# A change to a kernel

A Trainium2 kernel in raw Bass. Each change is traced through the code before it is run; then its result is given, and at the end why.

## The inputs

From the reference program:

~~~python
D_MODEL = 1024
BATCH = 1
SEQ = 256
DEPTH = 4
DEC_BATCH = 8
DEC_SEQ = 16
PAST_LEN = 128
CHUNK = 64
N_META = 16
N_MIXERS = 3
N_A = (DEPTH + N_MIXERS - 1) // N_MIXERS
N_B = (DEPTH + N_MIXERS - 2) // N_MIXERS
N_C = DEPTH // N_MIXERS
N_HEADS = 16
N_KV_HEADS = 4
HEAD_DIM = D_MODEL // N_HEADS
GROUP = N_HEADS // N_KV_HEADS
IDX_HEADS = 8
IDX_DIM = 64
TOP_K_MAX = 256
Q_BLOCK = 128
NEG_INF = -1e30
N_BUCKETS = 32
MAX_DISTANCE = 128
D_RNN = D_MODEL
LRU_BLOCKS = 4
LRU_BLOCK = D_RNN // LRU_BLOCKS
CONV_B = 4
LRU_C = 8.0
CONV_C = 3
D_FF = -(-8 * D_MODEL // (3 * 256)) * 256
RMS_EPS = 1e-6
kernel_name = "hybrid_dsa_rglru_shortconv_stream_step"
~~~

The reference program's inputs, by name, type and shape:

~~~text
x_prompt: float32 [1, 256, 1024]
x_sample: float32 [8, 16, 1024]
cache_k: float32 [2, 8, 128, 4, 64]
cache_v: float32 [2, 8, 128, 4, 64]
cache_kidx: float32 [2, 8, 128, 64]
state_h: float32 [1, 8, 1024]
state_conv_b: float32 [1, 8, 3, 1024]
state_conv_c: float32 [1, 8, 2, 1024]
meta_tokens: float32 [16, 1024]
rel_bias: float32 [32, 16]
norm_mix: float32 [4, 1024]
norm_ffn: float32 [4, 1024]
norm_final: float32 [1024]
a_wq: float32 [2, 1024, 1024]
a_wk: float32 [2, 1024, 256]
a_wv: float32 [2, 1024, 256]
a_wo: float32 [2, 1024, 1024]
a_wiq: float32 [2, 1024, 512]
a_wik: float32 [2, 1024, 64]
a_wiw: float32 [2, 1024, 8]
b_wy: float32 [1, 1024, 1024]
b_by: float32 [1, 1024]
b_wx: float32 [1, 1024, 1024]
b_bx: float32 [1, 1024]
b_conv_w: float32 [1, 4, 1024]
b_conv_b: float32 [1, 1024]
b_wr: float32 [1, 4, 256, 256]
b_br: float32 [1, 1024]
b_wi: float32 [1, 4, 256, 256]
b_bi: float32 [1, 1024]
b_lam: float32 [1, 1024]
b_wo: float32 [1, 1024, 1024]
b_bo: float32 [1, 1024]
c_win: float32 [1, 1024, 3072]
c_conv_w: float32 [1, 3, 1024]
c_wo: float32 [1, 1024, 1024]
f_wg: float32 [4, 1024, 2816]
f_wu: float32 [4, 1024, 2816]
f_wd: float32 [4, 2816, 1024]
~~~

## The kernel

This version passes the check below. Parts that the changes do not touch are left out, as marked.

~~~python
from contextlib import ExitStack
import numpy as np
import concourse.bass as bass
from concourse import mybir
F32 = mybir.dt.float32
F32R = mybir.dt.float32r
BF16 = mybir.dt.bfloat16
ALU = mybir.AluOpType
ACT = mybir.ActivationFunctionType
D = 1024
CH = D // 128
META, SEQ = 16, 256
NP_TOK = META + SEQ
NB, NQ, PAST = 8, 16, 128
T = NP_TOK + NB * NQ
S0 = NP_TOK
# ... lines 17 to 22 left out
KEYS_S = PAST + NQ
# ... lines 24 to 46 left out
    return k, sum(1 for kd, _ in REC[:k] if kd != "g")
WARM_UP, TAIL_BUSY = 17, 5
# ... lines 49 to 51 left out
C_ID, C_DUP, C_D16, C_BSEL = 0, 128, 256, 272
NCONST = 280
# ... lines 54 to 79 left out
ITEMS = [[it for g in GROUPS[a] for it in g] for a in range(2)]
# ... lines 81 to 89 left out
def turn_uses(a):
    at, k = [], 0
    for its in GROUPS[a]:
        kind, _, what = its[0]
# ... lines 94 to 111 left out
SLOT_COL = (0, 256, 128, 384)
# ... lines 113 to 148 left out
def program(nc, w_all, x_t, params, consts, rel_t, st_b, st_h, st_c, ck_t, cki_t, cv,
            y_t, k_t, v_t, ki_t, h_o, cb_o, cc_o):
    ctx = ExitStack()
    with ctx:
# ... lines 153 to 171 left out
        def sem(name):
            return ctx.enter_context(nc.semaphore(name))
# ... lines 174 to 182 left out
        gate_s, up_s, silu_s, hid_s = (sb(n, [128, T]) for n in ("gate_s", "up_s", "silu_s", "hid_s"))
        rsq = cursor[0]
        v_p = at("v_p", [128, 2, 12, 32], F32, rsq)
        sq, sqsum, std, rstd = (sb(n, [128, T]) for n in ("sq", "sqsum", "std", "rstd"))
        par = sb("par", [128, NPAR, CH])
        par2 = sb("par2", [128, 5, CH])
        cst = sb("cst", [128, NCONST])
        ones = sb("ones", [128, 128])
# ... lines 191 to 200 left out
        kiw = sb("kiw", [128, T])
        mask = [sb("mask_a", [128, KEYS_A], BF16), sb("mask_b", [128, KEYS_B], BF16),
                sb("mask_s", [128, KEYS_S + PAD_S], BF16)]
        fin = sb("fin", [128, 8])
# ... lines 205 to 211 left out
        ident = cst[:, C_ID:C_ID + 128]
        bm = [at("bm0", [128, NP_TOK], F32, rsq), at("bm1", [128, NP_TOK], F32, rsq + 1088), sb("bm2", [128, NP_TOK])]
        few = [sb(f"few{n}", [128, 128]) for n in range(2)]
        R = Region(rh, hbytes)
# ... lines 216 to 228 left out
        ki_s = R.sb("ki_s", [128, NB, KEYS_S])
        R = Region(rb, buf_bytes)
# ... lines 231 to 233 left out
        kiz = R.sb("kiz", [128, 2, NP_TOK])
        NR = 4
# ... lines 236 to 244 left out
        R = Region(rtemp, 4 * T * 4)
        NL = 5
# ... lines 247 to 251 left out
        yg = at("yg", [128, CH, T], F32, ra)
        R = Region(rh, hbytes)
# ... lines 254 to 262 left out
        R = Region(rh, hbytes)
# ... lines 264 to 268 left out
        bank = [ctx.enter_context(nc.psum_tensor(f"bank{n}", [128, 512], F32)) for n in range(8)]
# ... lines 270 to 274 left out
        evacuated = sem("evacuated")
# ... lines 276 to 279 left out
        ss_done = sem("ss_done")
# ... lines 281 to 296 left out
        step = sem("step")
        y_out = sem("y_out")
# ... lines 299 to 319 left out
        xc_fed = sem("xc_fed")
        gate_out = sem("gate_out")
        th_ready, decays = sem("th_ready"), sem("decays")
        q_ready, sqrt_ready = sem("q_ready"), sem("sqrt_ready")
        h0_ready, xs_ready = sem("h0_ready"), sem("xs_ready")
        tail, yh_ready, hy_hi = sem("tail"), sem("yh_ready"), sem("hy_hi")
        hist = sem("hist")
# ... lines 327 to 333 stand in the diff
            kind, _, what = item
            return (KEYS_A, KEYS_B)[what[0]] if kind == "prompt" else KEYS_S if kind == "sample" else META
        def turned(item):
            kind, _, what = item
            if kind == "prompt":
                return [META, META + 128] if what[0] else [META]
            return [0]
# ... lines 341 to 356 left out
        def aff(i, k, c):
            return c if i is None else i * k + c
        C0 = [0, 0, 0, META]
# ... lines 360 to 377 left out
        def out_views(a, g, dst):
# ... lines 379 to 382 left out
            if kind == "prompt":
                c = META + 128 * what[0]
                return [(ps[:, 0:512].rearrange("p (r q) -> p r q", r=4), dst[:, h, c:c + 128])]
            if kind == "sample":
                c = S0 + NQ * what
                return [(ps[rows[gi], :].rearrange("p (b1 b2 g r q) -> p g r b2 b1 q", b1=2, b2=2, g=2, r=4)[:, gi, :, b2],
                         dst[rows[gi], h, c:c + 64].rearrange("p r (b2 b1 q) -> p r b2 b1 q", b2=2, b1=2)[:, :, b2])
# ... lines 390 to 397 left out
        def _(sp):
# ... lines 399 to 411 left out
            for dst, src in ((cst, consts), (stb, st_b), (sth, st_h), (stc, st_c)):
                sp.dma_start(dst[:], src).then_inc(in_small, 16)
# ... lines 414 to 434 left out
            for m in (0, 4):
                sp.wait_ge(y_ready, m + 2)
                sp.dma_start(y_t[:, m:m + 2, :], yg[:, m:m + 2, META:T]).then_inc(y_out, 16)
            sp.wait_ge(y_out, 16 * 4)
        @block.gpsimd
        def _(pool):
            pool.memset(ones[:], 1.0).then_inc(pool_set, 1)
# ... lines 442 to 448 left out
            def load_core(a):
                pool.dma_start(bias_p[:], bass.AP(scratch.tensor, offset=RELW - 1 - (REL - META - 128) - (NP_TOK - 1),
                                                  ap=[[1, 128], [RELW, HEADS], [1, NP_TOK]])).then_inc(in_bias, 16)
                for pr in range(2):
                    pool.dma_start(bias_s[:, pr, :], bass.AP(scratch.tensor, offset=8 * pr * RELW + RELW - 1 - (REL - PAST) - (KEYS_S - 1),
                                   ap=[[RELW, 8], [1, NQ], [1, KEYS_S]])).then_inc(in_bias, 16)
                    pool.dma_start(bias_m[:, pr, :], bass.AP(scratch.tensor, offset=8 * pr * RELW + RELW - 1 - REL - (META - 1),
                                   ap=[[RELW, 8], [1, NQ], [1, META]])).then_inc(in_bias, 16)
                pool.dma_start(v_c[:], cv[a]).then_inc(in_bias, 16)
            def load_keys(a):
                pool.dma_start(ki_s[0:64, :, 0:PAST], cki_t[a]).then_inc(in_cache, 16)
                pool.dma_start(ki_s[64:128, :, 0:PAST], cki_t[a]).then_inc(in_cache, 16)
                for pr in range(2):
                    pool.dma_start(k_s[:, :, pr, 0:PAST], ck_t[a][:, pr]).then_inc(in_cache, 16)
            def squares(n, m, tile):
                if tile is not None:
                    pool.wait_ge(evacuated, tile + 1)
                if m == 0:
                    pool.wait_ge(ss_done, n)
                    pool.tensor_tensor(sqsum[:], x[:, m, :], x[:, m, :], ALU.mult).then_inc(acc_ready, 1)
                else:
# ... lines 470 to 472 left out
                    pool.tensor_tensor(sqsum[:], sqsum[:], sq[:], ALU.add).then_inc(acc_ready, 1)
# ... lines 474 to 476 left out
            def rows_of_core(a):
# ... lines 478 to 480 left out
                def biased(j):
# ... lines 482 to 486 left out
                    pool.tensor_tensor(bm[j % 3][:, 0:keys], backwards(bias_p[:, 4 * (2 * gp + gi) + r, 0:keys]), mask[t][:, 0:keys],
                                       ALU.add).then_inc(biased_ready, 1)
                def few_keys(n):
                    kind, gp, _ = ITEMS[a][n]
# ... lines 491 to 505 left out
            def recurrent(l):
# ... lines 507 to 511 left out
                def tap(m):
# ... lines 513 to 516 left out
                    pool.tensor_scalar(cv1[:, m % 2, 0:n], xe[:, m, 0:n], par[:, P_CW, m:m + 1], par[:, P_CB, m:m + 1],
                                       ALU.mult, ALU.add).then_inc(tap_ready, 1)
# ... lines 519 to 539 left out
                pool.tensor_copy(h_last, qq[:, :, S0 - 1:T:NQ].rearrange("p c e -> p e c")).then_inc(hist, 1)
# ... lines 541 to 551 left out
            for c, n, b in runs:
                pool.tensor_copy(rel_row[:, RELW - c - n:RELW - c], rel_sb[:, b:b + 1].to_broadcast([16, n])).then_inc(pool_set, 1)
# ... lines 554 to 557 left out
            pool.wait_ge(ss_done, 1)
            for v in lg:
                pool.memset(v[:], 0.0).then_inc(zeroed, 1)
            for l in range(DEPTH):
                if l in LAYER_OF_A:
# ... lines 563 to 572 left out
                    pool.dma_start(ki_t[a], kiw[0:64, :]).then_inc(out_sem, 16)
                    pool.wait_ge(evacuated, TILE0[l] + 9)
                    for gi in range(2):
                        rows = slice(64 * gi, 64 * gi + 64)
                        pool.dma_start(k_t[a][rows, :, 0:NP_TOK], kz[rows, gi, :, :]).then_inc(out_sem, 16)
                    for pr in range(2):
                        pool.dma_start(k_t[a][:, pr, NP_TOK:T].rearrange("p (b q) -> p b q", b=NB),
                                       k_s[:, :, pr, PAST:KEYS_S]).then_inc(out_sem, 16)
# ... lines 581 to 583 left out
                    recurrent(l)
                if l == 2:
                    pool.wait_ge(conv_ready, 3 * CH)
                    pool.tensor_copy(hist_c[:], histories(ce, CC_P, CC_S, 2, 1 + NB)).then_inc(hist, 1)
                    pool.wait_ge(hist, 3)
                    pool.dma_start(cc_o, hist_c[:]).then_inc(out_sem, 16)
                for m in range(CH):
# ... lines 591 to 596 stand in the diff
        def _(pe):
            def unit(i, u, k, blocks, rhs, c0, ps, first, last, fed_from=None, cols=128, done=True, half=None, after=None):
                s = u % RING
                if i is None and u == 0:
                    pe.wait_ge(first_lo, 1)
                else:
                    pe.wait_ge(lo_ready, aff(i, k, u + 1))
                hi, lo = rhs
                out = ps[0:cols, 0:T - c0]
                for n, (b, kc) in enumerate(blocks):
                    if i is None and u == 0 and b == 4:
                        pe.wait_ge(lo_ready, 1)
                    if fed_from is not None:
# ... lines 610 to 613 left out
                    mm = pe.matmul(out, wl, hi[:, kc, c0:T], start=False, stop=(last and n == len(blocks) - 1))
                    if done and n == len(blocks) - 1:
                        mm.then_inc(unit_used, 1)
                    elif half is not None and n == len(blocks) - 1:
                        mm.then_inc(half, 1)
                    if after is not None:
                        after(n)
            def bank_free(i, k, tile):
                if tile >= 4:
                    pe.wait_ge(evacuated, aff(i, k, tile - 3))
            full = [(b, b) for b in range(8)]
            def sum_squares(n):
# ... lines 626 to 629 left out
                pe.matmul(bank[4][:, 0:T], ones[:], sqsum[:], start=True, stop=True).then_inc(ss_done, 1)
            def project(l, u0, t0, n4, rhs, c0, fed_from, norm=None):
                if norm is not None:
# ... lines 633 to 653 left out
            def attention(l, a):
# ... lines 655 to 664 left out
                    sum_squares(2 * l)
                proj(1)
                proj(2, after=lambda n: sum_squares(2 * l) if not a and n == 2 else None)
                if not a:
                    proj(3)
                pe.wait_ge(evacuated, t0 + 1)
# ... lines 671 to 677 stand in the diff
                proj(3 if a else 4)
                pe.wait_ge(aux_ready, 3 * a + 2)
                pe.matmul(bank[5][:, 64:72], w_exp[:], cst[:, C_BSEL:C_BSEL + 8], start=True, stop=True).then_inc(aux_done, 1)
                if a:
                    proj(4)
                def score_bank(r):
# ... lines 684 to 687 left out
                def score(k):
                    if k < 0:
                        return
                    if k < 4:
                        pe.wait_ge(evacuated, t0 + 2 + k)
                        ps = score_bank(k)
                        pe.matmul(ps[:, 0:2 * KEYS_A], qi_t[:, k, 0:128], kiz[:, :, 0:KEYS_A],
                                  start=True, stop=True).then_inc(sc_done, 1)
                    elif k < 12:
                        ps, h = score_bank(k), k - 4
                        pe.matmul(ps[:, 0:KEYS_B], qi_t[:, h // 2, 128:256], kiz[:, h % 2, :],
                                  start=True, stop=True).then_inc(sc_done, 1)
                    elif k % 2 == 0 and k < 28:
# ... lines 701 to 705 left out
                        pe.matmul(ps[:, 0:KEYS_S], qi_blk[:, b, :], ki_s[:, b, :], start=True, stop=True).then_inc(sc_done, 1)
                    elif k % 2 and 15 <= k < 31:
# ... lines 708 to 711 left out
                        pe.matmul(bank[4][:, 0:KEYS_S], w_blk[:, b, :], relu_s[b % 2][:], start=(b == 0),
                                  stop=(b == NB - 1)).then_inc(wsum_done, 1)
                def values_by_token():
                    pe.wait_ge(evacuated, t0 + 9)
                    pe.wait_ge(relu_done, 20 * (a + 1))
                    pe.wait_ge(v_spread, 2 * (a + 1))
                    for n in range(5):
                        for ch in range(2):
                            col = 256 * (n % 2) + 128 * ch
                            if n < 2:
                                src = v_f[:, ch, META + 128 * n:META + 128 * n + 128]
                            else:
                                src = v_p[:, ch, 4 * (n - 2):4 * (n - 2) + 4, :].rearrange("p b k -> p (b k)")
                            mm = pe.transpose(bank[5 + n // 2][:, col:col + 128], src, ident)
                    mm.then_inc(vt_done, 1)
# ... lines 727 to 734 left out
                def dense(k, b):
# ... lines 736 to 738 left out
                    if k < 4:
                        j, kc, ends, (hi, lo) = 13 + k, b, (0, 7), inp
                        if b == 0:
                            pe.wait_ge(evacuated, t0 + j - (1 if k >= 2 else 3))
                    else:
# ... lines 744 to 746 left out
                        if b % 4 == 0:
                            pe.wait_ge(evacuated, t0 + j - 1)
# ... lines 749 to 752 left out
                    mm = pe.matmul(out, wl, hi[:, kc, c0:T], start=False, stop=(kc == ends[1]))
                    if b == 7:
                        mm.then_inc(unit_used, 1)
                    elif k >= 4 and b == 3:
                        mm.then_inc(half_done, 1)
                def logits(n):
                    kind, gp, what = ITEMS[a][n]
                    keys = width(ITEMS[a][n])
                    if n < 2:
                        pe.wait_ge(evacuated, t0 + 12 + n)
# ... lines 763 to 765 left out
                    if kind == "prompt":
                        t, gi, r = what
                        pe.wait_ge(evacuated, t0 + 9 + 4 * gp + r + 1)
                        mm = pe.matmul(ps, q_t[:, 4 * gp + r, 128 * t:128 * t + 128], kz[:, gi, gp, 0:keys], start=True, stop=True)
                    elif kind == "sample":
                        b = what
                        pe.wait_ge(masks, 3 * a + 3)
                        pe.wait_ge(evacuated, t0 + 9 + 4 * gp + 4)
                        pe.matmul(ps, sel_b[:, b, :], mask[2][:, 0:KEYS_S], start=True, stop=False)
                        mm = pe.matmul(ps, q_blk[:, gp, b, :], k_s[:, b, gp, :], start=False, stop=True)
                    else:
                        for gi in range(2):
                            mm = pe.matmul(ps, q_blk[:, gp, NB, :], kz[:, gi, gp, 0:META], start=(gi == 0), stop=(gi == 1))
                    mm.then_inc(lg_done, 1)
                def turn(n):
# ... lines 781 to 790 left out
                    for i, c in enumerate(turned(ITEMS[a][n])):
                        mm = pe.transpose(ps[:, 128 * (h + i):128 * (h + i) + 128], lg[n % NL][:, c:c + 128], ident)
                    if s == 3:
                        f = fours(a, g)
                        pe.wait_ge(few_ready, 4 * FB[a] + 4 * f + 4)
                        mm = pe.transpose(ps[:, 256:384], few[f % 2][:], ident)
                    if ends:
                        mm.then_inc(tr_done, 1)
                def values(g):
# ... lines 800 to 806 left out
                    if kind == "prompt":
# ... lines 808 to 814 left out
                        for s in range(4):
                            gi, c = s % 2, col + 128 * (s // 2)
                            v = 64 * (2 * gp + gi)
                            mm = pe.matmul(ps[64 * gi:64 * gi + 64, c:c + 128], v_meta[:, s, v:v + 64], few_turned(a, g),
                                           start=False, stop=(s >= 2))
                    elif kind == "sample":
# ... lines 821 to 825 left out
                        mm = pe.matmul(ps[:], v_tok[:, 2 + what // 4, 128 * gp:128 * gp + 128], few_t[:], start=False, stop=True)
                    else:
                        mm = pe.matmul(ps[:, 0:128], v_meta[0:META, 0, 128 * gp:128 * gp + 128], p[0:META, 0, 0:128],
                                       start=True, stop=True)
                    mm.then_inc(pv_done, 1)
                for n in range(N_IT[a] + LAG_PV + 1):
# ... lines 832 to 837 left out
                    for g, e in enumerate(LAST[a]):
# ... lines 839 to 842 left out
                for m in range(8):
                    j, u = 25 + m, u0 + 21 + m // 2
                    pe.wait_ge(evacuated, t0 + (j - 1 if m < 2 else j - 3))
                    unit(None, u, 0, [(4 * (m % 2) + b, 4 + b) for b in range(4)], (b_hi, b_lo), c0, bank[(t0 + j) % 4],
                         True, True, done=(m % 2 == 1), half=(first_done if m % 2 == 0 else None))
            def recurrent(l):
                u0, t0, f = UNIT0[l], TILE0[l], FED[l]
                for k, (kind, m) in enumerate(REC):
                    if kind == "g":
# ... lines 852 to 859 left out
                        continue
# ... lines 861 to 865 left out
                for part in range(2):
                    for m in range(CH):
                        if part == 0 and m == 0:
                            pe.wait_ge(gate_out, 4 * 4)
                        if part == 0 and m >= 4:
                            pe.wait_ge(evacuated, t0 + 9 + m)
# ... lines 872 to 879 left out
            for _ in range(WARM_UP):
                pe.matmul(bank[7][:, 0:128], ones[:], ones[:], start=True, stop=True)
            attention(0, 0)
            ffn(0)
            recurrent(1)
            ffn(1)
            conv(2)
# ... lines 887 to 905 stand in the diff
            act.dma_start(x[:, 1, :], x_t[:, 1, :]).then_inc(in_second, 16)
            act.dma_start(x[:, 4:6, :], x_t[:, 4:6, :]).then_inc(in_x[2], 16)
            def split(i, k, u):
                if i is None and u >= NU:
                    return
                s = u % RING
# ... lines 912 to 914 left out
                nc.scalar.activation(w_hi[:, s, :], raw[:, s, :], ACT.Copy).then_inc(hi_ready, 1)
            def normed(n, m, tile, dst, g):
                if tile is not None:
                    act.wait_ge(evacuated, tile + 1)
                nc.scalar.activation(dst[:, m, :], x[:, m, :], ACT.Copy, scale=par[:, g, m:m + 1]).then_inc(xhi, 1)
            tables = [-1]
            def table(func):
                tables[0] += 1
                nc.scalar.activation(warm[:, tables[0]:tables[0] + 1], ones[:, 0:1], func)
            def rms(n):
                if n == 0:
                    act.wait_ge(pool_set, 2)
                act.wait_ge(ss_done, n + 1)
                nc.scalar.activation(std[:], bank[4][:, 0:T], ACT.Sqrt, bias=eps_c[:], scale=1.0 / D).then_inc(std_ready, 1)
            def residual(l, u_end, tile, dst, g):
                table(ACT.Sqrt)
                for m in range(CH):
                    for u in range(u_end[m][0], u_end[m][1]):
                        split(None, 0, u + AHEAD)
# ... lines 934 to 939 stand in the diff
                table(ACT.Sqrt)
                for m in range(0, CH, 2):
                    split(None, 0, u + m // 2 + AHEAD)
                    if m:
                        normed(None, m - 1, tile + m - 1, dst, g)
                    normed(None, m, tile + m, dst, g)
                normed(None, CH - 1, tile + CH - 1, dst, g)
            def ffn(l):
# ... lines 948 to 951 left out
                with act.Fori(0, FCH // 2) as i:
                    for j in range(2):
                        split(i, 4, u0 + 2 * j + AHEAD)
                        split(i, 4, u0 + 2 * j + 1 + AHEAD)
                        act.wait_ge(evacuated, aff(i, 4, t0 + 2 * j + 1))
                        nc.scalar.activation(silu_s[:, c0:T], gate_s[:, c0:T], ACT.Silu).then_inc(silu_ready, 1)
                        act.wait_ge(hid_ready, aff(i, 2, FCH * l + j + 1))
                        dst = h_hi[:, bass.ds(i * 2 + j, 1), c0:T].rearrange("p o t -> p (o t)")
                        nc.scalar.activation(dst, hid_s[:, c0:T], ACT.Copy).then_inc(hid_hi, 1)
# ... lines 961 to 963 left out
            def attention(l, a):
# ... lines 965 to 969 left out
                def relu(r):
                    act.wait_ge(sc_done, 20 * a + r + 1)
                    src = bank[6 + r % 2]
                    if r < 12:
# ... lines 974 to 977 left out
                        dst = relu_p[s % NR][:, 0:keys]
                    else:
# ... lines 980 to 982 left out
                        keys = KEYS_S
                        dst = relu_s[b % 2][:]
                    nc.scalar.activation(dst, src[:, 0:keys], ACT.Relu).then_inc(relu_done, 1)
# ... lines 986 to 1000 left out
                def copies(n):
# ... lines 1002 to 1012 left out
                    if kind == "prompt" and what[0]:
                        nc.scalar.activation(p[:, 0:tiles, SLOT_COL[s]:SLOT_COL[s] + 128], src, ACT.Copy).then_inc(pt_copied, 1)
                    elif kind != "meta":
                        halves = p[:, 0:2, :].rearrange("p i (c q) -> p (i c) q", q=256)
                        nc.scalar.activation(halves[:, 0:tiles, 128 * (s // 2):128 * (s // 2) + 128], src, ACT.Copy).then_inc(pt_copied, 1)
                    else:
                        nc.scalar.activation(p[0:META, 0, 0:128], ps[0:META, 0:128], ACT.Copy).then_inc(pt_copied, 1)
                def values_of_meta():
                    act.wait_ge(vt_ready, a + 1)
                    for s in range(4):
                        ins = nc.scalar.activation(v_meta[:, s, :], bank[6][:, 0:256], ACT.Copy,
                                                   scale=cst[:, C_BSEL + 2 * s:C_BSEL + 2 * s + 1])
                    ins.then_inc(v_meta_ready, 1)
                def high(g):
# ... lines 1027 to 1029 left out
                    for src, dst in out_views(a, g, b_hi):
                        ins = nc.scalar.activation(dst, src, ACT.Copy)
                    ins.then_inc(o_hi, 1)
# ... lines 1033 to 1047 left out
            def recurrent(l):
                u0, t0 = UNIT0[l], TILE0[l]
                c4, nc4 = par2[:, 2, :], par2[:, 3, :]
                def gelu(m):
                    act.wait_ge(evacuated, t0 + rec_unit("y", m)[1] + 1)
                    nc.scalar.activation(y_b[:, m, :], y_b[:, m, :], ACT.Gelu_apprx_tanh, bias=par[:, P_BY, m:m + 1]).then_inc(gelu_ready, 1)
                def biased(m):
                    act.wait_ge(evacuated, t0 + rec_unit("x", m)[1] + 1)
                    for v in (xe[:, m, 3:XC_P], xe[:, m, XC_P:XCW].rearrange("p (b w) -> p b w", b=NB)[:, :, 3:XC_S]):
                        nc.scalar.activation(v, v, ACT.Identity, bias=par[:, P_BX, m:m + 1]).then_inc(xb_ready, 1)
                def high(m):
                    act.wait_ge(conv_ready, m + 1)
                    nc.scalar.activation(b_hi[:, m, :], xc[:, m, :], ACT.Copy).then_inc(conv_hi, 1)
# ... lines 1061 to 1081 left out
                def merged_high(m):
                    act.wait_ge(yh_ready, m + 1)
                    nc.scalar.activation(b_hi[:, m, :], y_b[:, m, :], ACT.Copy).then_inc(hy_hi, 1)
# ... lines 1085 to 1101 left out
            def conv(l):
                u0, t0 = UNIT0[l], TILE0[l]
                rms(2 * l)
                for m in range(CH):
# ... lines 1106 to 1108 left out
                    nc.scalar.activation(b_hi[:, m, :], hid_s[:], ACT.Copy).then_inc(conv_hi, 1)
# ... lines 1110 to 1116 left out
            nc.scalar.activation(w_hi[:, 0, 0:512], raw[:, 0, 0:512], ACT.Copy).then_inc(first_hi, 1)
            act.wait_ge(in_second, 16)
            normed(None, 1, None, a_hi, P_NMIX)
            nc.scalar.activation(w_hi[:, 0, 512:1024], raw[:, 0, 512:1024], ACT.Copy).then_inc(hi_ready, 1)
# ... lines 1121 to 1124 left out
            for m in range(CH):
                if m % 4 == 0:
                    split(None, 0, 1 + m // 4)
                nc.scalar.activation(squared[m][:], x[:, m, :], ACT.Square).then_inc(sq_in, 1)
            attention(0, 0)
            ffn(0)
            recurrent(1)
            ffn(1)
            conv(2)
            ffn(2)
            attention(3, 1)
# ... lines 1136 to 1144 stand in the diff
            def chain(ins):
                steps[0] += 1
                ins.then_inc(step, 1)
                dve.wait_ge(step, steps[0])
            def split(i, k, u):
                if i is None and u >= NU:
# ... lines 1151 to 1155 left out
            def normed(m, src_hi, dst, g):
                nhi[0] += 1
                dve.wait_ge(xhi, nhi[0])
                nc.vector.scalar_tensor_tensor(out=dst[:, m, :], in0=x[:, m, :], scalar=par[:, g, m:m + 1],
# ... lines 1160 to 1164 left out
            def scaled(dst, ps, c0=0, rows=128, src=None):
                src = ps[0:rows, 0:T - c0] if src is None else src
                return nc.vector.tensor_tensor(dst, src, rstd[0:rows, c0:T], ALU.mult)
            def residual(l, u_end, tile, c0, dst, g):
                for m in range(CH):
                    lo, hi = u_end[m]
                    for u in range(lo, hi):
                        split(None, 0, u + AHEAD)
# ... lines 1173 to 1178 stand in the diff
            def residual_pairs(u, ps, c0, first, g, bias=None):
                for m in range(CH):
                    if m % 2 == 0:
                        split(None, 0, u + m // 2 + AHEAD)
                        dve.wait_ge(first_done, first + m // 2 + 1)
                    else:
                        dve.wait_ge(unit_used, u + m // 2 + 1)
                    xm, out = x[:, m, c0:T], ps(m)[:, 0:T - c0]
                    if bias is None:
                        nc.vector.tensor_tensor(xm, out, xm, ALU.add).then_inc(evacuated, 1)
                    else:
                        nc.vector.scalar_tensor_tensor(out=xm, in0=out, scalar=bias[:, m:m + 1], in1=xm,
                                                       op0=ALU.add, op1=ALU.add).then_inc(evacuated, 1)
# ... lines 1192 to 1194 left out
            def ffn(l):
                u0, t0, c0 = UNIT0[l] + MIX[l], TILE0[l] + MIXT[l], C0[l]
                rms(2 * l + 1)
                with dve.Fori(0, FCH // 2) as i:
                    for j in range(2):
# ... lines 1200 to 1202 left out
                        scaled(gate_s[:, c0:T], bank[(t0 + 2 * j) % 4], c0).then_inc(evacuated, 1)
                        dve.wait_ge(unit_used, aff(i, 4, u0 + 2 * j + 2))
                        scaled(up_s[:, c0:T], bank[(t0 + 2 * j + 1) % 4], c0).then_inc(evacuated, 1)
                        dve.wait_ge(evacuated, aff(i, 4, t0 + 2 * j + 2))
                        dve.wait_ge(silu_ready, aff(i, 2, FCH * l + j + 1))
                        dve.wait_ge(fed, aff(i, 2, FED[l]["hid"] + j))
                        nc.vector.tensor_tensor(hid_s[:, c0:T], silu_s[:, c0:T], up_s[:, c0:T], ALU.mult).then_inc(hid_ready, 1)
# ... lines 1210 to 1216 left out
            def attention(l, a):
# ... lines 1218 to 1220 left out
                streams = lambda v: v.rearrange("p (b q) -> p b q", b=NB)
# ... lines 1222 to 1229 left out
                scaled(kiw[0:72, :], ps, rows=72).then_inc(evacuated, 1)
                def indexer_q(j):
# ... lines 1232 to 1234 left out
                    nc.vector.tensor_tensor(qi_t[:, j, :], ps[:, META:S0], rstd[:, META:S0], ALU.mult)
                    for par_, p in enumerate(rows):
                        c = 64 * par_ + NQ * j
                        ins = nc.vector.tensor_tensor(qi_blk[p, :, c:c + NQ], streams(ps[p, S0:T]), streams(rstd[p, S0:T]), ALU.mult)
                    ins.then_inc(evacuated, 1)
                indexer_q(0)
# ... lines 1241 to 1247 stand in the diff
                        w_exp[:, 64 * par_:64 * par_ + 64].rearrange("p (h q) -> p h q", h=4),
# ... lines 1249 to 1255 stand in the diff
                    indexer_q(2)
                dve.wait_ge(aux_done, 2 * a + 2)
                diag = bass.AP(w_blk[:].tensor, offset=w_blk[:].offset, ap=[list(w_blk[:].ap[0]), [128 + NQ, NB], [1, NQ]])
                nc.vector.tensor_tensor(
                    diag, cst[:, C_D16:C_D16 + 16].rearrange("p (o q) -> p o q", o=1).to_broadcast([128, NB, NQ]),
                    bank[5][:, 64:72].rearrange("p (b o) -> p b o", o=1).to_broadcast([128, NB, NQ]), ALU.mult).then_inc(aux_ready, 1)
# ... lines 1262 to 1264 left out
                def sums(r):
# ... lines 1266 to 1270 left out
                    for n, h in enumerate(heads):
                        src = relu_p[s % NR][:, keys * n:keys * n + keys]
                        if h == 0:
                            ins = nc.vector.tensor_scalar(w, src, w_tok[:, t, 0:1], None, ALU.mult)
                        else:
                            ins = nc.vector.scalar_tensor_tensor(out=w, in0=src, scalar=w_tok[:, t, h:h + 1], in1=w,
                                                                 op0=ALU.mult, op1=ALU.add)
                        if n < len(heads) - 1:
                            chain(ins)
                    ins.then_inc(summed, 1)
                    dve.wait_ge(summed, s + 1)
                def admitted(t):
                    c = META + CHUNK * (2 * t + 1)
# ... lines 1284 to 1289 left out
                def keys_out(k):
# ... lines 1291 to 1293 left out
                    if k < 2:
                        for gi, p in enumerate(rows):
                            nc.vector.tensor_tensor(kz[p, gi, k, :], ps[p, 0:S0], rstd[p, 0:S0], ALU.mult)
                        nc.vector.tensor_tensor(k_s[:, :, k, PAST:KEYS_S], streams(ps[:, S0:T]), streams(rstd[:, S0:T]),
                                                ALU.mult).then_inc(evacuated, 1)
                    else:
                        scaled(v_f[:, k - 2, :], ps).then_inc(evacuated, 1)
                def queries(dst, src, r):
                    return nc.vector.scalar_tensor_tensor(out=dst, in0=src, scalar=HD ** -0.5, in1=r, op0=ALU.mult, op1=ALU.mult)
                def queries_out(m, ps):
# ... lines 1304 to 1306 left out
                    queries(q_t[:, m, :], ps[:, META - c0:S0 - c0], rstd[:, META:S0])
                    for gi, p in enumerate(rows):
# ... lines 1309 to 1311 left out
                        ins = queries(q_blk[p, gp, 0:NB, c:c + NQ], streams(ps[p, S0 - c0:T - c0]), streams(rstd[p, S0:T]))
                    ins.then_inc(evacuated, 1)
# ... lines 1314 to 1318 left out
                def few_out(g):
# ... lines 1320 to 1324 left out
                    for s in range(4):
                        rows = slice(32 * s, 32 * s + 32)
                        ins = nc.vector.tensor_copy(few_t[rows, SLOT_COL[s]:SLOT_COL[s] + 128], turned[rows, :])
                    ins.then_inc(few_spread, 1)
                def spread():
                    dve.wait_ge(evacuated, t0 + 9)
                    nc.vector.tensor_copy(v_p[:, :, 4:12, 0:NQ], v_f[:, :, S0:T].rearrange("p c (b q) -> p c b q", b=NB)).then_inc(v_spread, 1)
                    nc.vector.tensor_copy(v_p[:, :, 0:4, 0:META], v_f[:, :, 0:META].rearrange("p c (o q) -> p c o q", o=1)
                                          .to_broadcast([128, 2, 4, META])).then_inc(v_spread, 1)
# ... lines 1334 to 1366 left out
                nc.vector.tensor_copy(work[2][:, 0:KEYS_S], bank[4][:, 0:KEYS_S]).then_inc(scores_copied, 1)
# ... lines 1368 to 1403 left out
                def low(g):
                    dve.wait_ge(o_hi, OB[a] + OUT[a][g][0] + 1)
                    for (src, dst), (_, hi) in zip(out_views(a, g, b_lo), out_views(a, g, b_hi)):
                        ins = nc.vector.tensor_tensor(dst, src, hi.bitcast(F32), ALU.subtract)
                    ins.then_inc(o_ready, 1)
                def half_out(m):
# ... lines 1410 to 1413 left out
                    xm = x[:, m, c0:T]
# ... lines 1415 to 1452 left out
            def recurrent(l):
# ... lines 1454 to 1483 left out
                def recur(m0):
# ... lines 1485 to 1494 left out
                    for n, m in enumerate(pair):
                        dve.wait_ge(tail, 3 * m0 + 3 + n)
                        nc.vector.tensor_tensor_scan(qq[:, m, :], a_r[:, m, :], xc[:, m, :], 0.0, ALU.mult, ALU.add).then_inc(tail, 1)
# ... lines 1498 to 1522 left out
            def conv(l):
# ... lines 1524 to 1529 left out
                for m in range(CH):
                    def taken(j, dst):
                        split(None, 0, u0 + 3 * m + j + AHEAD)
                        dve.wait_ge(unit_used, u0 + 3 * m + j + 1)
                        scaled(dst[:], bank[(t0 + 3 * m + j) % 4]).then_inc(evacuated, 1)
                    taken(0, gate_s)
                    taken(1, up_s)
                    dve.wait_ge(evacuated, t0 + 3 * m + 2)
                    nc.vector.tensor_tensor(ce[:, m, 2:CC_P], gate_s[:, 0:S0], up_s[:, 0:S0], ALU.mult).then_inc(conv_ready, 1)
# ... lines 1539 to 1551 left out
                    dve.wait_ge(evacuated, t0 + 3 * m + 3)
# ... lines 1553 to 1558 left out
            def constants():
# ... lines 1560 to 1567 left out
                nc.vector.tensor_copy(
                    sel_b[:].rearrange("p b (r q) -> p b r q", r=8),
                    bass.AP(cst[:].tensor, offset=cst[:, C_ID:C_ID + 128].offset,
                            ap=[list(cst[:].ap[0]), [NQ, NB], [0, 8], [1, NQ]])).then_inc(consts_made, 1)
            def softplus():
                s = lambda k: small[:, k, :]
                dve.wait_ge(set_up, 2)
                chain(nc.vector.tensor_scalar(s(3), s(2), 2.0, None, ALU.add))
# ... lines 1576 to 1578 left out
                chain(nc.vector.tensor_scalar(s(6), s(5), 1.0 / 17, 1.0 / 15, ALU.mult, ALU.add))
                for k in (13, 11, 9, 7, 5, 3, 1):
                    chain(nc.vector.tensor_tensor(s(6), s(6), s(5), ALU.mult))
                    chain(nc.vector.tensor_scalar(s(6), s(6), 1.0 / k, None, ALU.add))
# ... lines 1583 to 1585 left out
                chain(nc.vector.tensor_tensor(par2[:, 2, :], s(6), s(7), ALU.add))
# ... lines 1587 to 1602 left out
            def added(m, k):
                nc.vector.tensor_tensor(squared[m][:], squared[m][:], squared[k][:], ALU.add).then_inc(part_sq, 1)
            split(None, 0, 1)
            for n, m in enumerate((0, 2, 4, 6)):
# ... lines 1607 to 1615 left out
            attention(0, 0)
            softplus()
            ffn(0)
            recurrent(1)
            ffn(1)
            conv(2)
            ffn(2)
# ... lines 1623 to 1637 stand in the diff
    n = w.shape[1] // 128
    return w.reshape(8, 128, n, 128).transpose(2, 1, 0, 3).reshape(n, 128, 1024)
def _units(a):
    units = []
    for l in range(DEPTH):
        s = l // 3
        if l % 3 == 0:
# ... lines 1645 to 1666 left out
def kernel(**inputs):
# ... lines 1668 to 1674 left out
    consts[0:64, C_DUP:C_DUP + 64] = consts[0:64, C_DUP + 64:C_DUP + 128] = eye[0:64, 0:64]
# ... lines 1676 to 1681 left out
    ins = {
# ... lines 1683 to 1690 left out
        "ck_t": a["cache_k"].reshape(n_a, NB, PAST, 2, 2, HD).transpose(0, 4, 5, 3, 1, 2).reshape(n_a, 128, 2, NB, PAST),
# ... lines 1692 to 1694 left out
    ins = {k: np.ascontiguousarray(v) for k, v in ins.items()}
# ... lines 1696 to 1717 left out
~~~

## The check

Each version is built for the chip and then run in the instruction-level simulator with its race detector on. The run must end, and the outputs must be finite and agree with the reference within bounds. A version can fail by a data race, a semaphore race, a deadlock, NaN or inf, wrong values, a read of memory that it has not written, or a refusal by the build. The simulator fills memory that was never written with NaN and refuses most reads of bytes that still belong to an earlier tile.

## Change 1, to the kernel above

~~~diff
--- before.py
+++ after.py
@@ -327,7 +327,8 @@
         gated = sem("gated")
         gained = sem("gained")
         sq_in, part_sq = sem("sq_in"), sem("part_sq")
-        last_sq = sem("last_sq")
+        last_sq, front_sq, front_x, diag_ready = sem("last_sq"), sem("front_sq"), sem("front_x"), sem("diag_ready")
+        row_copied, y_pool = sem("row_copied"), sem("y_pool")
         rows_out = sem("rows_out")
         y_ready = sem("y_ready")
         def width(item):
@@ -591,6 +592,10 @@
                     squares(2 * l + 1, m, TILE0[l] + MIXT[l] - CH + m)
                 for m in range(CH - (l == DEPTH - 1)):
                     squares(2 * l + 2, m, TILE0[l] + MIXT[l] + 44 + m)
+            pool.wait_ge(row_copied, 1)
+            for m in (6, 7):
+                pool.wait_ge(gained, m + 1)
+                pool.tensor_tensor(yg[:, m, META:T], yg[:, m, META:T], silu_s[:, 0:T - META], ALU.mult).then_inc(y_pool, 1)
             n_out = OUTS[DEPTH - 1]
             pool.wait_ge(out_sem, 16 * n_out)
         @block.tensor
@@ -671,7 +676,6 @@
                 pe.wait_ge(rstd_ready, 2 * l + 1)
                 if a == 0:
                     pe.wait_ge(in_small, 64)
-                pe.matmul(bank[4][:, 0:T], cst[0:64, C_DUP:C_DUP + 128], kiw[0:64, :], start=True, stop=True)
                 for n, c in enumerate((META, META + 128, S0)):
                     mm = pe.transpose(bank[5][:, 8 * n:8 * n + 8], kiw[64:72, c:c + 128], cst[64:72, C_ID + 64:C_ID + 72])
                 mm.then_inc(aux_done, 1)
@@ -887,19 +891,23 @@
             ffn(2)
             attention(3, 1)
             ffn(3)
+            tile_of = lambda v, c: v[:, META + 128 * c:META + 128 * c + 128]
             pe.wait_ge(acc_ready, acc_count(8, CH - 1))
+            for c in range(3):
+                pe.matmul(bank[4][:, 8 * c:8 * c + 8], tile_of(sqsum, c), ones[:, 0:8], start=(c == 0), stop=False)
             for _ in range(TAIL_BUSY):
                 pe.matmul(bank[7][:, 0:128], ones[:], ones[:], start=True, stop=True)
+            pe.wait_ge(front_sq, 1)
+            for c in range(2):
+                pe.matmul(bank[4][:, 8 * c:8 * c + 8], tile_of(gate_s, c), ones[:, 0:8], start=False, stop=False)
             pe.wait_ge(last_sq, 1)
+            pe.matmul(bank[4][:, 16:24], tile_of(gate_s, 2), ones[:, 0:8], start=False, stop=True).then_inc(ss_done, 1)
+            for _ in range(TAIL_BUSY - 2):
+                pe.matmul(bank[7][:, 0:128], ones[:], ones[:], start=True, stop=True)
             for c in range(3):
-                for n, v in enumerate((sqsum, gate_s)):
-                    mm = pe.matmul(bank[4][:, 8 * c:8 * c + 8], v[:, META + 128 * c:META + 128 * c + 128], ones[:, 0:8],
-                                   start=(n == 0), stop=(n == 1))
-            mm.then_inc(ss_done, 1)
-            for _ in range(TAIL_BUSY):
-                pe.matmul(bank[7][:, 0:128], ones[:], ones[:], start=True, stop=True)
-            pe.wait_ge(last_sq, 2)
-            pe.matmul(bank[5][:, 0:T - META], ones[:], up_s[:, 0:T - META], start=True, stop=True).then_inc(rows_out, 1)
+                pe.wait_ge(diag_ready, c + 1)
+                mm = pe.matmul(bank[5][:, 128 * c:128 * c + 128], ones[:], up_s[:, 128 * c:128 * c + 128], start=True, stop=True)
+            mm.then_inc(rows_out, 1)
         @block.scalar
         def _(act):
             act.dma_start(x[:, 0, :], x_t[:, 0, :]).then_inc(in_x[0], 16)
@@ -934,6 +942,9 @@
                     if dst is not None:
                         normed(None, m, tile + m, dst, g)
                     elif g == P_NFIN:
+                        if m == CH - 1:
+                            act.wait_ge(front_x, 1)
+                            nc.scalar.activation(gate_s[:, META:META + 256], x[:, m, META:META + 256], ACT.Square).then_inc(front_sq, 1)
                         act.wait_ge(evacuated, tile + m + 1)
                         nc.scalar.activation(yg[:, m, :], x[:, m, :], ACT.Copy, scale=par[:, g, m:m + 1]).then_inc(gained, 1)
             def residual_pairs(u, tile, dst, g):
@@ -1136,9 +1147,12 @@
             ffn(3)
             act.wait_ge(ss_done, 9)
             nc.scalar.activation(fin[:, 0:3], bank[4][:, 0:24:8], ACT.Sqrt, bias=eps_c[:], scale=1.0 / D).then_inc(std_ready, 1)
-            for m in (2, 6):
-                act.wait_ge(y_ready, m + 2)
-                act.dma_start(y_t[:, m:m + 2, :], yg[:, m:m + 2, META:T]).then_inc(y_out, 16)
+            act.wait_ge(rows_out, 1)
+            nc.scalar.activation(silu_s[:, 0:T - META], bank[5][:, 0:T - META], ACT.Copy).then_inc(row_copied, 1)
+            act.wait_ge(y_ready, 4)
+            act.dma_start(y_t[:, 2:4, :], yg[:, 2:4, META:T]).then_inc(y_out, 16)
+            act.wait_ge(y_pool, 2)
+            act.dma_start(y_t[:, 6:8, :], yg[:, 6:8, META:T]).then_inc(y_out, 16)
         @block.vector
         def _(dve):
             steps = [0]
@@ -1173,6 +1187,10 @@
                     dve.wait_ge(unit_used, hi)
                     ps = bank[(tile + m) % 4][:, 0:T - c0]
                     xm = x[:, m, c0:T]
+                    if dst is None and m == CH - 1:
+                        nc.vector.tensor_tensor(xm[:, 0:256], ps[:, 0:256], xm[:, 0:256], ALU.add).then_inc(front_x, 1)
+                        nc.vector.tensor_tensor(xm[:, 256:384], ps[:, 256:384], xm[:, 256:384], ALU.add).then_inc(evacuated, 1)
+                        continue
                     nc.vector.tensor_tensor(xm, ps, xm, ALU.add).then_inc(evacuated, 1)
                     if dst is not None:
                         normed(m, dst[0], dst[1], g)
@@ -1241,7 +1259,7 @@
                 dve.wait_ge(aux_done, 2 * a + 1)
                 chain(nc.vector.tensor_scalar(w_tok[:].rearrange("p t h -> p (t h)"), bank[5][:, 0:24], float(np.float32(IH ** -0.5)), None, ALU.mult))
                 for par_, p in enumerate(rows):
-                    ins = nc.vector.tensor_copy(kiz[p, par_, :], bank[4][p, 0:NP_TOK])
+                    ins = nc.vector.tensor_copy(kiz[p, par_, :], kiw[0:64, 0:NP_TOK])
                 ins.then_inc(aux_ready, 1)
                 for par_ in range(2):
                     ins = nc.vector.tensor_tensor(
@@ -1249,7 +1267,8 @@
                         cst[:, C_D16:C_D16 + 16].rearrange("p (o q) -> p o q", o=1).to_broadcast([128, 4, 16]),
                         w_tok[:, 2, par_:8:2].rearrange("p (h o) -> p h o", o=1).to_broadcast([128, 4, 16]), ALU.mult)
                 ins.then_inc(aux_ready, 1)
-                nc.vector.tensor_copy(ki_s[:, :, PAST:KEYS_S], streams(bank[4][:, S0:T])).then_inc(step, 1)
+                nc.vector.tensor_copy(ki_s[0:64, :, PAST:KEYS_S], streams(kiw[0:64, S0:T]))
+                nc.vector.tensor_copy(ki_s[64:128, :, PAST:KEYS_S], streams(kiw[0:64, S0:T])).then_inc(step, 1)
                 steps[0] += 1
                 indexer_q(1)
                 if a == 0:
@@ -1623,15 +1642,15 @@
             attention(3, 1)
             ffn(3)
             dve.wait_ge(evacuated, TILE0[3] + MIXT[3] + T_FFN)
-            nc.vector.tensor_tensor(gate_s[:], x[:, CH - 1, :], x[:, CH - 1, :], ALU.mult).then_inc(last_sq, 1)
+            back = x[:, CH - 1, META + 256:T]
+            nc.vector.tensor_tensor(gate_s[:, META + 256:T], back, back, ALU.mult).then_inc(last_sq, 1)
             dve.wait_ge(std_ready, 9)
             chain(nc.vector.reciprocal(fin[:, 4:7], fin[:, 0:3]))
-            by_token = lambda v: v.rearrange("p (t q) -> p t q", t=3)
-            nc.vector.tensor_tensor(by_token(up_s[:, 0:T - META]), ident.rearrange("p (o q) -> p o q", o=1).to_broadcast([128, 3, 128]),
-                                    fin[:, 4:7].rearrange("p (t o) -> p t o", o=1).to_broadcast([128, 3, 128]), ALU.mult).then_inc(last_sq, 1)
-            dve.wait_ge(gained, CH)
+            for c in range(3):
+                nc.vector.tensor_scalar(up_s[:, 128 * c:128 * c + 128], ident, fin[:, 4 + c:5 + c], None, ALU.mult).then_inc(diag_ready, 1)
             dve.wait_ge(rows_out, 1)
-            for m in range(CH):
+            for m in range(6):
+                dve.wait_ge(gained, m + 1)
                 nc.vector.tensor_tensor(yg[:, m, META:T], yg[:, m, META:T], bank[5][:, 0:T - META], ALU.mult).then_inc(y_ready, 1)
 HEAD_OF = [8 * (j // 4) + j % 4 + 4 * half for j in range(CH) for half in range(2)]
 def _tiles(w):
~~~

### Trace

1. Hunks in order.
 - Semaphores: adds `front_sq`, `front_x`, `diag_ready`, `row_copied`, `y_pool`.
 - GpSimd tail: multiplies `yg` chunks 6 and 7 by `silu_s`.
 - PE attention: drops the duplicating matmul into `bank[4]`.
 - PE tail: sums of squares go piecewise into `bank[4]` columns 0:24, then three matmuls go into `bank[5]`.
 - ACT residual: squares `x[:, 7, 16:272]` into `gate_s`.
 - ACT tail: copies `bank[5]` to `silu_s` and re-gates one output DMA, that of chunks 6 and 7.
 - DVE residual: splits chunk 7.
 - DVE attention: `kiz` and `ki_s` now come from `kiw`.
 - DVE tail: squares the back part, makes three diagonals, multiplies six chunks.

2. Attention, removed matmul. It wrote `bank[4]`, and its readers were the `kiz` copy and the `ki_s` copy; both now read `kiw[0:64, ...]`. `aux_done` was and is incremented by the transposes, `mm.then_inc(aux_done, 1)`, so no increment went with the removed line. The later `bank[4]` user, `w_blk` at `start=(b == 0)`, resets its own group. The wait on `rstd_ready` stays in front.

3. Is `kiw` complete when DVE reads it back? DVE writes it with `scaled(kiw[0:72, :], ps, rows=72).then_inc(evacuated, 1)`. The Trainium skill (VectorE page) warns that a same-engine read after write is not safe by queue order alone. Here PE does `pe.wait_ge(evacuated, t0 + 1)`, transposes `kiw[64:72]`, increments `aux_done`, and DVE does `dve.wait_ge(aux_done, 2 * a + 1)`. That wait closes the order.

4. Operand shapes there. `kiz[p, par_, :]` is 64 by 272 and `kiw[0:64, 0:NP_TOK]` is 64 by 272. For par 1 the output is the other half of the partitions, while there is a single SBUF input starting at 0. The two-input quadrant hazard needs two SBUF tensor inputs, so it does not apply. The held() model keeps separate start quadrants for input and output. No printed rule forbids the 64-partition shift, though the Trainium skill does not say outright that it is allowed. `ki_s[64:128, :, 128:144]` from `streams(kiw[0:64, 272:400])` is 64 by 8 by 16 on both sides. `step` is incremented once and `steps[0] += 1` matches it. The first half has no increment, but it precedes the second on DVE's strict FIFO queue.

5. DVE residual, chunk 7. With layer 3, `c0` is 16, so `xm` is 384 wide: the front is x columns 16:272 and the back 272:400. The front increments `front_x` to 1 and the back increments `evacuated` once, so the tile count is unchanged. Could `dst is None` hold in an earlier residual? Those call lines are left out. The ACT side pairs this branch with `elif g == P_NFIN`, which fits the final call only.

6. ACT residual at m = 7. `act.wait_ge(front_x, 1)` precedes the read of `x[:, 7, 16:272]`. The destination `gate_s` was last read by ACT's own Silu and written by DVE before an `evacuated` wait that ACT made. Then `act.wait_ge(evacuated, tile + m + 1)` covers the back before the whole chunk is read. DVE issues front and back without waiting on ACT, so no cycle forms.

7. PE tail, `bank[4]`. Trip c = 0 has start=True and clears the bits of the bank; c = 1 and 2 have start=False and overwrite on clear bits at columns 8:16 and 16:24. After `front_sq`, c = 0 and 1 add `gate_s` 16:144 and 144:272. After `last_sq` 1, columns 16:24 add 272:400. Each token tile gets `sqsum` plus chunk 7 exactly once. The old content of `bank[4]` was read for std 8 before DVE's residual, and `acc_ready` depends on that residual's `evacuated` counts. `ss_done` reaches 9 and ACT waits for 9.

8. Diagonals. `chain(nc.vector.reciprocal(fin[:, 4:7], fin[:, 0:3]))` waits before `fin[:, 4 + c:5 + c]` is used as a scalar. Trips c = 0, 1, 2 write `up_s` 0:128, 128:256, 256:384; PE waits `diag_ready` 1, 2, 3. Each `bank[5]` matmul has start=True and its own columns; clearing bits leaves earlier data standing. `rows_out` is attached to the last matmul, and the Trainium skill says matmuls complete in program order, so all 384 columns are then valid.

9. Output counts. `y_ready` now ends at 6: SP waits for 2 and 6, ACT waits for 4. `y_pool` ends at 2. `y_out` gets two DMAs from SP and two from ACT, 64 in all. DVE's `gained` waits are 1 to 6 and GpSimd's are 7 and 8. `yg` chunks 6 and 7 are touched by GpSimd alone after ACT. GpSimd reads SBUF only, since `silu_s` is the copy. `silu_s` was last read by DVE's `hid_s` multiply, which ACT followed through `hid_ready`.

10. Who reads `bank[5]` after `rows_out`? ACT: `act.wait_ge(rows_out, 1)` and then `nc.scalar.activation(silu_s[:, 0:T - META], bank[5][:, 0:T - META], ACT.Copy)`. DVE: `dve.wait_ge(rows_out, 1)`, `dve.wait_ge(gained, m + 1)`, then `tensor_tensor(... bank[5][:, 0:T - META] ...)` for m = 0 to 5. Does `gained` delay DVE past the copy? No: all eight `gained` increments come from ACT's residual, ahead of its Sqrt and therefore ahead of the diagonals, so they are already met. Does DVE wait on `row_copied`? Only GpSimd does.

11. Thus one increment releases both engines onto all 128 partitions of the same bank. The Trainium skill's PSUM page counts a ScalarE read against a VectorE read on one bank and quadrant as a `PSUM_COLLISION`, disjoint columns or not, with wrong data for the readers. The ACT copy covers 384 columns and DVE's first multiply covers 384 columns, so they overlap on an ordinary schedule. Before the change DVE was the only reader of that bank at the tail. The printed passing code makes ACT wait `vt_ready`, not `vt_done`, before reading `bank[6]`; who increments it is left out.

12. Weighing. Counts, fresh names and values close. The one open place is the unordered pair of `bank[5]` reads in the tail. The remaining doubt is whether the detector charges two reads of a bank as a conflict; the check lists PSUM bank conflicts only through its race detector. If it does, that conflict is met first, after all layers have run. The forecast is a bank conflict between ACT and DVE on `bank[5]`, with passing as the close alternative.

Verdict before the run: it fails with a data race (chance of passing: 43 in 100).

### Result

The version failed with a data race.

~~~text
PsumBankConflict: PSUM bank conflict (core 0): DVE READ(bank5) and the earlier Activation READ(bank5) both use PSUM bank 5, partitions 0-31, and nothing orders them: the earlier instruction is Activation instruction #1020 and engine DVE is only synchronized with Activation instructions through #1019.
Prior Instruction I-9219 : ACT Activation wait:S[rows_out]>=1 out=[dt.float32@silu_s_59_set:[[400, 128], [1, 384]]] in=[dt.float32@bank5_set:[[512, 128], [1, 384]], 0, 1, 0] func=ActivationFunctionType.Copy  update:S[row_copied]++1
Current Instruction I-12192 : DVE TensorTensor wait:S[gained]>=1 out=[dt.float32@yg_136_set+16:[[3200, 128], [1, 384]]] in=[dt.float32@yg_136_set+16:[[3200, 128], [1, 384]], dt.float32@bank5_set:[[512, 128], [1, 384]]] op=AluOpType.mult  update:S[y_ready]++1
~~~

## Trying a fix

Step 11 found this: `rows_out` reaching 1 releases both Activation I-9219 (#1020) and DVE I-12192 onto `bank5`, partitions 0-31, while DVE is synchronized only through #1019. DVE must also wait for `row_copied`, incremented by that very copy; no other printed tail pair shares the slip.

~~~diff
--- before.py
+++ after.py
@@ -1650,4 +1650,5 @@
                 nc.vector.tensor_scalar(up_s[:, 128 * c:128 * c + 128], ident, fin[:, 4 + c:5 + c], None, ALU.mult).then_inc(diag_ready, 1)
             dve.wait_ge(rows_out, 1)
+            dve.wait_ge(row_copied, 1)
             for m in range(6):
                 dve.wait_ge(gained, m + 1)
~~~

`row_copied` reaches 1 only when the ACT copy completes, so all six DVE reads of `bank[5]` follow it. No cycle forms: the copy needs `rows_out`, which needs only the diagonals DVE has already issued. GpSimd and DVE both wait for the same single increment without consuming it. `y_ready` still ends at 6, `y_pool` at 2 and `y_out` at 64. The remaining risk is a fault hidden in the GpSimd multiplies or in the output values. Chance of passing: 91 in 100.

The patched version passed the check.

The passing run confirms that the added wait removes the reported conflict and exposes no second fault in the simulator; it was not run on a chip. The patch cures the fault and keeps the whole change, giving up only the overlap of ACT's copy with DVE's multiplies. "DVE must also wait for `row_copied`" is too strong: the opposite order would also serve, with ACT waiting `y_ready` at 6 before its copy.

## Why change 1 failed

A ScalarE read and a VectorE read of one PSUM bank and quadrant need an order between them, although neither writes. The rule comes from the Trainium skill's PSUM page, which reports `PSUM_COLLISION` (status 1004) and mostly wrong data for the readers. Before the change DVE was the bank's only printed reader at the tail, so `rows_out` alone was enough.

On a chip. The unpatched pair could meet this collision; no version of this kernel was run on one.

The trace in hindsight. The forecast named the right conflict, though it left passing at 43 in 100. Steps 10 and 11 decided it, and both hold. The counts hold when recounted: `y_ready` 6, `y_pool` 2, `y_out` 4 × 16 = 64, and 3 × 128 = 384 columns. The result settles step 12's doubt: the checker charges two reads of one bank. Step 4's partition shift (0:64 to 64:128) is accepted by the checker, since the patched version keeps it and passes. Step 5 rested on unseen call lines, inferring the final call from `P_NFIN`. Step 7's claim that `bank[4]` was free, by way of `acc_ready`, leans partly on left-out lines.

To carry over. When a change gives a second engine a read of a PSUM bank that another engine already reads, check that waits, direct or through another engine, order the two reads as they would have to order a read and a write; on trn2 two reads of one bank and quadrant by ScalarE and VectorE collide, and a shared producer semaphore does not order them.
